# A change to a kernel

A Trainium2 kernel in raw Bass. Each change is traced through the code before it is run; then its result is given, and at the end why.

## The inputs

From the reference program:

~~~python
D_MODEL = 1024
BATCH = 1
SEQ = 256
DEPTH = 1
GRID_W = 64
CTX_LEN = 256
CHUNK = 64
GLA_HEADS = 4
GLA_DK = 64
GLA_DV = 128
GLA_GATE_RANK = 16
GLA_GATE_TAU = 16.0
RET_HEADS = 4
RET_DK = 128
RET_DV = 128
RET_GAMMA_EXP0 = 5
ROPE_BASE = 10000.0
N_EXPERTS = 16
EC_CAPACITY_FACTOR = 2
EXPERT_FF = 1408
N_ADA = 6
EPS = 1e-6
GLA_QK = GLA_HEADS * GLA_DK
GLA_V = GLA_HEADS * GLA_DV
RET_QK = RET_HEADS * RET_DK
RET_V = RET_HEADS * RET_DV
MIX_WIDTH = GLA_V + RET_V
IN_WIDTHS = (GLA_QK, GLA_QK, GLA_V, 2 * GLA_GATE_RANK, GLA_V, RET_QK, RET_QK, RET_V, RET_V)
IN_WIDTH = sum(IN_WIDTHS)
IN_SPLIT_POINTS = tuple(int(p) for p in np.cumsum(IN_WIDTHS)[:-1])
F32 = jnp.float32
DEPTH_2 = 2
D_MIX = D_MODEL
N_MIXERS = 4
GROUP_W = D_MIX // N_MIXERS
N_PARTS = 10
D_IN = N_PARTS * GROUP_W
CONV_A_K = 31
DIFF_HEADS = 4
DIFF_DQK = GROUP_W // (2 * DIFF_HEADS)
DIFF_DV = 2 * DIFF_DQK
ROPE_HALF = DIFF_DQK // 2
Q_BLOCK = 128
CHUNK_2 = 128
SG_GROUPS = 4
CONV_D_K = 3
def setup_inputs(seed=0):
    out = dict(first_inputs(seed))
    for name, value in second_inputs(seed + 1).items():
        if name != "x":
            out[name + "_2"] = value
    return out
def setup_inputs(seed=0):
    import zlib
    import numpy as np
    out = dict(_drawn_inputs(seed))
    spreads = {}
    factors = {'norm1_w': 4.676,
     'gla_gate_b': 5.121,
     'gla_norm_w': 8.0,
     'ret_norm_w': 7.799,
     'norm2_w': 5.976,
     'conv_a_b_2': 8.0,
     'ln_a_g_2': 7.263,
     'ln_a_b_2': 64.0,
     'lam_q1_2': 4.025,
     'lam_k1_2': 5.82,
     'lam_q2_2': 8.0,
     'lam_k2_2': 8.0,
     'subln_g_2': 7.027,
     'sg_ln_g_2': 7.622,
     'sg_ln_b_2': 64.0,
     'sg_b_2': 7.55,
     'norm2_g_2': 3.54}
    for name, (base, spread) in spreads.items():
        noise = np.random.default_rng([zlib.crc32(name.encode()), seed]).standard_normal(out[name].shape)
        drawn = base * np.exp(spread * noise) if base else spread * noise
        out[name] = jnp.asarray(drawn.astype(out[name].dtype))
    for name, factor in factors.items():
        out[name] = (out[name] * factor).astype(out[name].dtype)
    return out
~~~

## The kernel

This version passes the check below. Parts that the changes do not touch are left out, as marked.

~~~python
from contextlib import ExitStack
import numpy as np
import concourse.bass as bass
from concourse import mybir
F32 = mybir.dt.float32
F32R = mybir.dt.float32r
ACT = mybir.ActivationFunctionType
ALU = mybir.AluOpType
AX = mybir.AxisListType
P = 128
T = 256
N2 = 2 * T
D = 1024
KT = D // P
EPS = 1e-6
# ... lines 16 to 20 left out
E, CAP, FF = 16, 32, 1408
FT = FF // P
FQ = FF // 4
GW = 256
D_FF = 4096
DQ = 32
LAM_INIT = [0.8 - 0.6 * float(np.exp(-0.3 * l)) for l in range(2)]
EXP_CLAMP = 43.0
SLOT = 4096
# ... lines 30 to 97 left out
def build(nc, ap, out):
    with ExitStack() as ctx:
        TOTAL = 53003
        big = ctx.enter_context(nc.sbuf_tensor("big", [P, TOTAL], F32))
        PB = [ctx.enter_context(nc.psum_tensor(f"bank{i}", [P, 512], F32))[:, :] for i in range(8)]
        BIG_AT = nc.sbuf_base - 4 * TOTAL
        sems = {}
        def S(name):
            if name not in sems:
                sems[name] = ctx.enter_context(nc.semaphore(name))
            return sems[name]
# ... lines 109 to 115 left out
        def view(off, *dims, parts=slice(0, P)):
            n = 1
            for d in dims:
                n *= d
            a = big[parts, off:off + n]
            if len(dims) == 2:
                a = a.rearrange("p (a b) -> p a b", a=dims[0])
            if len(dims) == 3:
                a = a.rearrange("p (a b c) -> p a b c", a=dims[0], b=dims[1])
            if len(dims) == 4:
                a = a.rearrange("p (a b c d) -> p a b c d", a=dims[0], b=dims[1], c=dims[2])
            return a
        def pers_view(name, *dims):
            return view(PERS + names2[name][0], *dims)
        resid = pers_view("resid", KT, N2)
        h = pers_view("h", KT, N2)
        wr = pers_view("wr", KT, E)
        csil = pers_view("csil", 2, KT, 32)
        modv = pers_view("modv", 3, 48, 2)
        asc = pers_view("asc", 6, KT, 2)
        rs = pers_view("rs", N2)
        rm = pers_view("rm", 16)
        w_sq, eps_t = rm[:, 0:8], rm[:, 8:9]
# ... lines 139 to 144 left out
        def v0(name, *dims):
            return view(PERS + names2["v0"][0] + V0_AT[name][0], *dims)
        SW_AT = names2["cR"][0] + C2_N
        V2_BASE = SW_AT + 2 * 4 * P
        def v2(layer, name, *dims):
            return view(PERS + V2_BASE + layer * V2_N + V2_AT[name][0], *dims)
        assert C2_N + 2 * 4 * P + 2 * V2_N <= C1_N
        sgw = view(PERS + SW_AT, 2, 4, P)
        ident, ones, sel2 = c0("ident", P), c0("ones", P), c0("sel2", 2)
# ... lines 154 to 181 left out
        H_AT = PERS + names2["h"][0]
# ... lines 183 to 218 left out
        GLU_W, CX_W = T + 30, T + 2
        B4, b4_end = offsets([
# ... lines 221 to 225 left out
        qf, uf, sv = b4("qf", 2, T), b4("uf", 2, T), b4("sv", 2, GW)
# ... lines 227 to 229 left out
        cx = b4("cx", 2, 1, CX_W)
        Eb = b4("E", 2, 2, 512)
# ... lines 232 to 238 stand in the diff
        mix = h
        part2, dg = view(PERS + V2_BASE + 2 * V2_N, 256), view(PERS + V2_BASE + 2 * V2_N + 256, 2, P)
        assert V2_BASE - names2["cR"][0] + 2 * V2_N + 512 <= C1_N
# ... lines 242 to 258 left out
        C_TILES = [("A", "gate", 0), ("A", "gate", 1), ("D", "val", 0), ("D", "val", 1), ("A", "q", 0), ("A", "q", 1),
# ... lines 260 to 294 left out
        h_hi = [parts32r(f"h_hi{k}", 3 * SLOT + k * N2, N2) for k in range(KT)]
        h_lo = [parts32r(f"h_lo{k}", H_AT + k * N2, N2) for k in range(KT)]
# ... lines 297 to 349 left out
        def unit_done(layer, i, n):
            c, q = n // 4 % 2, n % 4
# ... lines 352 to 358 stand in the diff
            def link(ins):
                n[0] += 1
                ins.then_inc(S(name), 1)
                eng.wait_ge(S(name), n[0])
            return link
        def bc(a, axis, shape):
            return a.unsqueeze(axis).to_broadcast(shape)
# ... lines 366 to 386 left out
        class Tiles:
# ... lines 388 to 391 left out
                return len(self.owner) - 1
# ... lines 393 to 399 stand in the diff
            nf, nk = T, (T, N2)[layer]
            def fm(col, m, owner, dst, func, n=nf):
                return (P, n, False, col + m * P, None, owner, dst, func)
            out = [[fm(256, m, "A", tg[:, m, 0:nf], "sigmoid") for m in range(2)]
                   + [fm(0, m, "D", glu[:, m, 0:nf // T, 15:15 + T], ("times", tg[:, m, 0:nf], m)) for m in range(2)],
                   [fm(0, m, "A", tc[:, m, 0:nf], None) for m in range(2)]
                   + [fm(256, m, "D", cx[:, m, 0:nf // T, 1:1 + T], ("times", tc[:, m, 0:nf], m)) for m in range(2)],
                   [fm(0, m, "A", qf[:, m, 0:nf], None) for m in range(2)]
                   + [fm(256, m, "A", kf[:, m, 0:nk], None, nk) for m in range(2)],
                   [(P, nk, True, 0, None, "A", vt[:, m * nk // T:(m + 1) * nk // T, :], None) for m in range(2)]
                   + [fm(256, m, "A", uf[:, m, 0:nf], "gelu") for m in range(2)],
                   [(P, nf, True, 0, None, "A", sv[:, m * nf // T:(m + 1) * nf // T, :], "gelu") for m in range(2)]
                   + [fm(256, m, "A", bgf[:, m, 0:nf], None) for m in range(2)]]
            return out
# ... lines 414 to 418 left out
        for l_ in range(2):
            PROJ2_AT.append(at)
            at += sum(len(g) for g in proj2_tiles(l_))
            OUT2_AT.append(at)
            at += KT
# ... lines 424 to 430 stand in the diff
            return sum(t[5] == "D" for g in groups for t in g)
        D_TILES_AFTER_OUT = [n_d(proj1_tiles()) + 1 + KT + sum(n_d(proj2_tiles(x)) + KT for x in range(l_ + 1))
                             for l_ in range(2)]
        A_TILES_BEFORE = [n_a(proj1_tiles()), n_a(proj1_tiles()) + n_a(proj2_tiles(0))]
# ... lines 435 to 450 left out
        def _(sp):
# ... lines 452 to 489 left out
            sp.wait_ge(S("tile_in"), PROJ1_END[-1] + KT)
            wg, wu = ap["w_exp_gate"], ap["w_exp_up"]
            wd = ap["w_exp_down"][0].rearrange("e (p t) n -> e p t n", t=FT)
            for n in range(12 * E):
                i, q = n // 12, n % 12
                if n >= 6:
                    sp.wait_ge(S("moe_used"), n - 5)
                if q < 8:
                    dst, src = moe_slot(n % 6, 2, FF), wg[i, q] if q < 4 else wu[i, q - 4]
                else:
                    a, b = DOWN_T[q - 8]
                    dst, src = moe_slot(n % 6, b - a, D), wd[i][:, a:b, :]
                if n in (2, 4, 5):
                    late = {2: 21, 4: 22, 5: 23}[n]
                    sp.wait_ge(S("ada_ps"), late - 1)
                    ada_load(late)
                sp.dma_start(dst, src).then_inc(S(f"moe_full{n % 6}"), 16)
# ... lines 507 to 515 stand in the diff
                mlp_loads.append([used[s] + (3, 2, 2, 0)[s] for s in range(4)])
                def part_load(q):
                    load(q % 3, slot(q % 3, KT, 512),
                         ap["w_in_2"][layer, q] if q < 5 else ap["w_out_2"][layer, q - 5],
                         units_split(layer, 4 * (q + 1)))
                def mlp_load(i, x):
                    s, c = MLP_SLOT[x], x % 2
                    dst, src = (slot(s, KT, 512), w1[2 * i + c]) if x < 2 else (slot(s, 4, D), w2[2 * i + c])
                    load(MLP_SEM[x], dst, src, (S("w_lo_ready"), b + 16 * i + 4 * (x + 1)))
                def halves(first, last):
# ... lines 526 to 553 stand in the diff
            pool.dma_start(wgz, ap["wgz"]).then_inc(S("gate_in"), 16)
            pool.dma_start(gw[0:33, :], ap["gw"]).then_inc(S("gate_in"), 16)
# ... lines 556 to 558 left out
            pool.dma_start(resid[:, :, T:N2], ap["ctx2T"]).then_inc(S("second_in"), 16)
# ... lines 560 to 564 left out
            pool.dma_start(big[:, at:at + 2 * V2_N], ap["v2"]).then_inc(S("second_in"), 16)
# ... lines 566 to 585 left out
            for layer in range(2):
                for n, j in enumerate(POOL_UNITS):
# ... lines 588 to 594 stand in the diff
                                                 ALU.mult)
                        i_.then_inc(S("x_scaled"), 1)
                        pool.wait_ge(S("x_scaled"), 1)
                        G.tensor_tensor(resid[:, :, 0:T], resid[:, :, 0:T], bc(rs[:, T:N2], 1, [P, KT, T]), ALU.mult) \
                            .then_inc(S("x_in2"), 1)
        @block.tensor
        def _(pe):
# ... lines 602 to 606 left out
            def mm(o, l, r, start=True, stop=True):
                return nc.tensor.matmul(o, l, r, start=start, stop=stop)
# ... lines 609 to 640 left out
            def ada_step(*chunks):
                ada_columns()
                for i in chunks:
                    ada_rows(i)
            def norm_sums(k, n):
                sq = sq_out if ROLLED.get(k) == "out" else h
                for t in range(KT):
                    if k == 3:
                        pe.wait_ge(S("sq_a"), SQ_AT[k] + (2 * t + 2 if t < 4 else t + 5))
                    else:
                        pe.wait_ge(S("sq_a"), SQ_AT[k] + (t + 1 if k else min(t + 1, 4)))
                    if k in (0, 3) and t >= 4:
                        pe.wait_ge(S("sq_d"), t - 3 + (4 if k else 0))
                    m = mm(PB[SS_BANK[k]][:, 0:n], ones, sq[:, t, 0:n], t == 0, t == KT - 1)
                m.then_inc(S("ss"), 1)
# ... lines 656 to 701 left out
                    q = tiles.add("D")
# ... lines 703 to 872 left out
            pe.wait_ge(S("tile_out_D"), tiles.owner.count("D"))
# ... lines 874 to 1108 left out
            pe.wait_ge(S("acc_done"), 2 * E)
# ... lines 1110 to 1116 stand in the diff
                    else:
                        pe.wait_ge(S("ln_in"), 2 * layer + 4)
                    for m_ in range(2):
# ... lines 1120 to 1124 left out
                def unit_product(j, n, tok_major, owner):
                    t = tiles.add(owner)
# ... lines 1127 to 1132 stand in the diff
                            a = (j % 2 * n // GW + x) * P
# ... lines 1134 to 1142 left out
                def pair_begin(j, owner):
# ... lines 1144 to 1146 left out
                    for sem, count in units_split(layer, j + 2):
                        pe.wait_ge(sem, count)
                    return ts
                def pair_product(j, ts, k, h_before, first, last):
                    pe.wait_ge(S("h_split"), h_before + 1)
                    for x, t in enumerate(ts):
                        m = split_product(PB[t % 4][:, 0:nf], w_parts(j + x, k), (h_hi[k][:, 0:nf], h_lo[k][:, 0:nf]),
                                          first, last)
# ... lines 1155 to 1166 stand in the diff
                    pe.wait_ge(S("ada2_part"), n + 1)
                    for q in range(2):
                        m = mm(PB[7][:, 256 + 4 * n + 2 * q:258 + 4 * n + 2 * q], part2[:, q * P:(q + 1) * P], sel2)
                    m.then_inc(S("ada2_cols"), 1)
                def ada_step(n):
# ... lines 1172 to 1177 stand in the diff
                        mm(PB[4], c2("rot2", P), qf[:, :, 0:T]).then_inc(S("rope2_ps"), 1)
                        mm(PB[5], c2("rot2", P), kf[:, :, 0:T]).then_inc(S("rope2_ps"), 1)
                    for x, (_, n, tok_major, _, _, owner, _, _) in enumerate(group):
# ... lines 1181 to 1184 left out
                                pair_product(0, ts, k, KT + 24 * layer + k, k == 0, k == KT - 1)
# ... lines 1186 to 1192 stand in the diff
                units = attn_units(layer)
                u0 = UNIT_AT[layer]
                def scores(u):
                    s_, qt, hh = units[u]
                    if u >= 2:
                        pe.wait_ge(S("exp_done"), u0 + u - 1)
# ... lines 1199 to 1203 left out
                def weigh_values(u):
                    s_, qt, hh = units[u]
                    pe.wait_ge(S("wt_ready"), u0 + u + 1)
# ... lines 1207 to 1209 left out
                    m.then_inc(S("pv_ps"), 1)
# ... lines 1211 to 1239 left out
                pe.wait_ge(S("exp_done"), u0 + len(units))
# ... lines 1241 to 1246 left out
                pe.wait_ge(S("osq_ready"), layer + 2)
                mm(PB[4], c2("ones64", P), tc).then_inc(S("oss_ps"), 1)
                for x in range(2, KT):
                    pair_product(20, ts, MIX_ORDER[x], hb + x, False, x == KT - 1)
                for q in range(2, KT):
# ... lines 1252 to 1258 stand in the diff
                    for c in range(2):
                        for q in range(4):
# ... lines 1261 to 1263 left out
                            pe.wait_ge(S("w_lo_ready"), b + 16 * i + n + 1 + (paired and n == 0))
                            pe.wait_ge(S("h1_relu"), 32 * layer + 8 * i + n + 1 + (paired and n == 0))
                            for k in range(KT):
                                if paired and n == 0:
                                    pe.wait_ge(S("h_split"), hb + k + 1)
                                for x in range(2 if paired and n == 0 else 1):
                                    m = split_product(PB[q + x][:, 0:nf], w_parts(n + x, k),
# ... lines 1271 to 1276 stand in the diff
                            n = 8 + 4 * c + dt // 2
# ... lines 1278 to 1292 left out
        def _(act):
# ... lines 1294 to 1303 left out
            def norm_sqrt(k, n):
                A(rm[:, 9:10], eps_t, ACT.Sqrt)
                act.wait_ge(S("ss"), SS_AT[k] + 1)
                A(rs[:, 0:n], PB[SS_BANK[k]][:, 0:n], ACT.Sqrt, bias=eps_t, scale=1.0 / D).then_inc(S("rms"), 1)
# ... lines 1308 to 1366 left out
                        i_.then_inc(S("tile_out_A"), 1)
# ... lines 1368 to 1433 left out
                act.wait_ge(S("tile_out_D"), n_d(proj1_tiles()) + 1 + mt + 1)
# ... lines 1435 to 1492 left out
            def ctx_step(step):
                for x, base in enumerate((C_SQ1, C_SQ2)):
# ... lines 1495 to 1503 left out
                    if step in (base + 3, base + 4):
                        for t in range(4 * (step - base - 3), 4 * (step - base - 2)):
                            act.wait_ge(S("c_hs"), KT * x + t + 1)
                            A(c_h[:, t, :], c_h[:, t, :], ACT.Identity,
                              bias=modv[:, 1, 24 * x + t, 1:2]).then_inc(S("c_h"), 1)
# ... lines 1509 to 1526 left out
                if step == C_LN + 2:
                    act.wait_ge(S("ln_out"), 1)
                    for m_ in range(2):
                        i_ = A(c_mix[:, m_, :], c_tg[:, m_, :], ACT.Silu, bias=v2(0, "lab", 2)[:, m_:m_ + 1],
                               scale=v2(0, "lag", 2)[:, m_:m_ + 1])
# ... lines 1532 to 1552 left out
            FUNC = {None: ACT.Copy, "silu": ACT.Silu, "gelu": ACT.Gelu_apprx_tanh, "sigmoid": ACT.Sigmoid}
            for layer in range(2):
                nf = T
                k0 = 3 + 2 * layer
                def ada2_out(n):
                    act.wait_ge(S("ada2_used"), n + 1)
                    if n:
                        act.wait_ge(S("ada2_cols"), n)
                    A(part2[:, 0:256], PB[7][:, 0:256], ACT.Copy).then_inc(S("ada2_part"), 1)
# ... lines 1562 to 1570 left out
                def h_high(tiles_):
                    for k in tiles_:
                        A(h_hi[k][:, 0:nf], h[:, k, 0:nf], ACT.Copy).then_inc(S("h_hi_ready"), 1)
                for j in range(NWB):
                    w_high(j)
                if layer == 0:
# ... lines 1577 to 1585 stand in the diff
                    for M, N, tok_major, _, _, owner, dst, func in group:
                        j = n - PROJ2_AT[layer]
                        if owner == "A":
                            act.wait_ge(S("tile_in"), n + 1)
                            src = PB[n % 4][0:M, 0:N]
# ... lines 1591 to 1605 stand in the diff
                    act.wait_ge(S("amax"), u0 + u + 1)
                    if u >= 2:
                        act.wait_ge(S("wt_ps"), u0 + u - 1)
                    for comp in range(2):
                        i_ = A(Eb[:, u % 2, comp, :], PB[2 * (u % 2) + comp], ACT.Exp,
                               bias=s4[:, 16 + 2 * (u % 2) + comp:17 + 2 * (u % 2) + comp],
                               accum_out=s4[:, 20 + 2 * (u % 2) + comp:21 + 2 * (u % 2) + comp])
                    i_.then_inc(S("exp_done"), 1)
                exps(0)
                for u, (s_, qt, hh) in enumerate(units):
# ... lines 1616 to 1619 left out
                    if u == 7:
                        act.wait_ge(S("ln_var"), layer + 2)
                        A(rs[:, 0:nf], rs[:, 0:nf], ACT.Sqrt).then_inc(S("ln_std"), 1)
                    act.wait_ge(S("wt_ps"), u0 + u + 1)
                    if u >= 2:
                        act.wait_ge(S("pv_ps"), u0 + u - 1)
                    A(WT[:, u % 2, :], PB[4], ACT.Copy).then_inc(S("wt_ready"), 1)
                    if layer == 0 and len(ADA_AT_UNIT[u]) > 1:
                        ada2_out(ADA_AT_UNIT[u][1])
# ... lines 1629 to 1647 stand in the diff
                for q in range(KT):
# ... lines 1649 to 1655 stand in the diff
                        c, q = n // 4, n % 4
# ... lines 1657 to 1660 left out
                        if n < 12 or not last:
                            m, r = (n + NWB) % 16, i + (n >= 12)
                            if m % 4 == 0:
# ... lines 1664 to 1671 stand in the diff
                        if n < 8:
                            act.wait_ge(S("h1_sq"), 32 * layer + 8 * i + n + 1)
                            A(h1_hi[c][:, q, 0:nf], h1[:, c, q, 0:nf], ACT.Copy).then_inc(S("h1_hi_ready"), 1)
# ... lines 1675 to 1680 left out
        def _(dve):
# ... lines 1682 to 1685 left out
            def tt(o, a, b, op):
                return V.tensor_tensor(o, a, b, op)
            def norm_apply(k, n, first=0, last_=KT):
                rstd = rs
# ... lines 1690 to 1698 stand in the diff
                        i_ = V.scalar_tensor_tensor(h[:, t, 0:T], resid[:, t, 0:T], asc[:, a, t, 0:1], rstd[:, 0:T],
# ... lines 1700 to 1718 left out
            def norm_rest(k, n):
                dve.wait_ge(S("rms"), SS_AT[k] + 1)
                link(V.reciprocal(rs[:, 0:n], rs[:, 0:n]))
                return norm_apply(k, n)
            TAPS_AT = [0]
            d_out = [n_d(proj1_tiles()) + 1 + KT]
# ... lines 1725 to 1738 left out
            def scales(*sets, first=0, last=KT):
                for k in sets:
                    layer, w, row = NORM_SETS[k]
                    i_ = V.scalar_tensor_tensor(asc[:, k, first:last, :], modv[:, layer, row + first:row + last, :], 1.0,
                                                bc(v0("norms", 8, KT)[:, w, first:last], 2, [P, last - first, 2]),
                                                ALU.add, ALU.mult)
                link(i_)
# ... lines 1746 to 1768 left out
                            .then_inc(S("tile_out_D"), 1)
# ... lines 1770 to 1773 left out
                    V.tensor_copy(gz[0:32, :], PB[n % 4][0:32, 0:N2]).then_inc(S("tile_out_D"), 1)
# ... lines 1775 to 1903 left out
                                       ALU.mult, ALU.add).then_inc(S("tile_out_D"), 1)
# ... lines 1905 to 2045 left out
                    V.tensor_copy(c_s4[:, 56:57], c_s4[:, 0:1]).then_inc(S("ln_in"), 1)
# ... lines 2047 to 2108 left out
                    c_taps(c_cx, c_tc, v2(0, "cdw", 2, 3), x, None)
# ... lines 2110 to 2138 left out
            for layer in range(2):
                nf, ns = T, 1
                k0 = 3 + 2 * layer
                def w_low(j):
# ... lines 2143 to 2145 left out
                    tt(proj_split(w_lo, j), proj_unit(layer, j) if j < 28 else w_unit(j - 28),
                       proj_split(w_hi, j).bitcast(F32), ALU.subtract).then_inc(S("w_lo_ready"), 1)
# ... lines 2148 to 2154 left out
                if layer == 0:
                    dve.wait_ge(S("ss"), SS_AT[3] + 1)
                    link(V.tensor_scalar(rs[:, T:N2], PB[4][:, 0:T], EPS / D, EPS * EPS, ALU.mult, ALU.add))
                    V.scalar_tensor_tensor(rs[:, 0:T], PB[4][:, T:N2], 1.0 / D, rs[:, T:N2], ALU.mult, ALU.add) \
                        .then_inc(S("rr_var"), 1)
                    norm_rest(3, T)
# ... lines 2161 to 2167 stand in the diff
                link(tt(s4[:, 24:56].rearrange("p (a b) -> p a b", a=1), lam[:, 0:1, 0, :], lam[:, 0:1, 1, :], ALU.mult))
                link(V.reduce_sum(s4[:, 0:1], s4[:, 24:56], AX.X))
                link(tt(s4[:, 24:56].rearrange("p (a b) -> p a b", a=1), lam[:, 1:2, 0, :], lam[:, 1:2, 1, :], ALU.mult))
                V.reduce_sum(s4[:, 1:2], s4[:, 24:56], AX.X).then_inc(S("lam_in"), 1)
# ... lines 2172 to 2176 left out
                def taps(src, acc, w, first, last, bias):
                    for x in range(first, last):
                        for m in range(2):
                            win, sc = src[:, m, 0, x:x + T], w[:, m, x:x + 1]
                            if x:
                                dve.wait_ge(S("taps"), TAPS_AT[0] - 1)
                                i_ = V.scalar_tensor_tensor(acc[:, m, :], win, sc, acc[:, m, :], ALU.mult, ALU.add)
                            elif bias is not None:
                                i_ = V.tensor_scalar(acc[:, m, :], win, sc, bias[:, m:m + 1], ALU.mult, ALU.add)
                            else:
                                i_ = V.tensor_scalar(acc[:, m, :], win, sc, None, ALU.mult)
                            i_.then_inc(S("taps"), 1)
                            TAPS_AT[0] += 1
                def conv_a(first, last):
                    taps(glu, acca, v2(layer, "caw", 2, 31), first, min(last, 31), v2(layer, "cab", 2))
                for g, group in enumerate(proj2_tiles(layer)[:2]):
                    for x, (M, N, _, _, _, owner, dst, func) in enumerate(group):
                        if owner == "D":
                            dve.wait_ge(S("tile_in"), n + 1)
                            dve.wait_ge(S("tile_out_A"), a_out)
                            tt(dst, PB[n % 4][0:M, 0:N].rearrange("p (s t) -> p s t", s=ns),
                               func[1].rearrange("p (s t) -> p s t", s=ns), ALU.mult).then_inc(S("tile_out_D"), 1)
# ... lines 2199 to 2203 left out
                        if g:
                            if x == 0:
                                dve.wait_ge(S("tile_out_D"), d_out[0])
# ... lines 2207 to 2213 stand in the diff
                    link(tt(t2, PB[4 + x][:, :].rearrange("p (a b) -> p a b", a=2), bc(c2("sin2", T), 1, [P, 2, T]), ALU.mult))
                    link(tt(src[:, :, 0:T], src[:, :, 0:T], bc(c2("cos2", T), 1, [P, 2, T]), ALU.mult))
                    i_ = tt(src[:, :, 0:T], src[:, :, 0:T], t2, ALU.add)
# ... lines 2217 to 2240 stand in the diff
                w_low(19 + NWB)
                units = attn_units(layer)
                u0 = UNIT_AT[layer]
                def maxima(u):
                    dve.wait_ge(S("asc_ps"), u0 + u + 1)
                    for comp in range(2):
                        c_ = 16 + 2 * (u % 2) + comp
# ... lines 2248 to 2264 stand in the diff
                            i_ = V.scalar_tensor_tensor(acca[:, m_, 0:nf], PB[5][:, 0:nf], -1.0 / GW, acca[:, m_, 0:nf],
                                                        ALU.mult, ALU.add)
                        link(i_)
                        tt(ln_sq[:, :, 0:nf], acca[:, :, 0:nf], acca[:, :, 0:nf], ALU.mult).then_inc(S("ln_in"), 1)
                    if u == 4:
                        dve.wait_ge(S("tile_out_A"), A_TILES_BEFORE[layer] + n_a(proj2_tiles(layer)))
                        dve.wait_ge(S("taps"), TAPS_AT[0])
                        tt(mix[:, 6:8, 0:nf], accd[:, :, 0:nf], bgf[:, :, 0:nf], ALU.mult).then_inc(S("yd_ready"), 1)
# ... lines 2273 to 2302 left out
                tt(mix[:, 4:6, 0:nf], mix[:, 4:6, 0:nf], uf[:, :, 0:nf], ALU.mult).then_inc(S("yc_ready"), 1)
                h_low(2)
                h_low(3)
                dve.wait_ge(S("o_rms"), layer + 1)
# ... lines 2307 to 2319 left out
                for dt in range(KT):
# ... lines 2321 to 2335 stand in the diff
                        dve.wait_ge(S("h1_relu"), 32 * layer + 8 * i + n + 1 + 4)
# ... lines 2337 to 2343 left out
                def h1_low(i, n):
                    c, q = n // 4, n % 4
# ... lines 2346 to 2353 stand in the diff
                            dve.wait_ge(S("w_hi_ready"), split_no(layer, 28) + 16 * i + n + NWB + 1)
                            tt(round_split(w_lo, m), w_unit(m), round_split(w_hi, m).bitcast(F32), ALU.subtract) \
# ... lines 2356 to 2358 left out
                with dve.Fori(0, 3) as i:
# ... lines 2360 to 2366 stand in the diff
    def fm(a):
# ... lines 2368 to 2375 left out
    norms = [I["norm1_w"][0], I["norm2_w"][0], I["final_norm_w"], I["norm1_g_2"][0], I["norm1_g_2"][1],
             I["norm2_g_2"][0], I["norm2_g_2"][1], I["final_g_2"]]
    bada = [I["b_ada"][0], I["ada_b_2"][0], I["ada_b_2"][1]]
# ... lines 2379 to 2403 left out
    ada, halves, ffs = range(0, 6 * D, 512), range(0, D, 512), range(0, D_FF, 512)
# ... lines 2405 to 2441 left out
~~~

## The check

Each version is built for the chip and then run in the instruction-level simulator with its race detector on. The run must end, and the outputs must be finite and agree with the reference within bounds. A version can fail by a data race, a semaphore race, a deadlock, NaN or inf, wrong values, a read of memory that it has not written, or a refusal by the build. The simulator fills memory that was never written with NaN and refuses most reads of bytes that still belong to an earlier tile.

## Change 1, to the kernel above

~~~diff
--- before.py
+++ after.py
@@ -232,7 +232,9 @@
         acca, accd = tg, tc
         ln_sq = view(B4["glu"][0], 2, T)
         sv_sq = view(B4["cx"][0], 2, GW)
-        ada2 = [view(B4["ada2"][0] + n * KT * 256, KT, 256) for n in range(2)]
+        ada2 = [view(B4["ada2"][0] + n * KT * 256, KT, 256) for n in range(2)] + [view(B4["E"][0] + 1024, KT, 256)]
+        assert B4["WT"][0] + 1024 == B4["E"][0] + 1024 + KT * 256
+        sv_dev = view(B4["E"][0] + 512, 2, GW)
         rope_t = view(B4["E"][0], 2, T)
         WT = b4("WT", 2, 512)
         s4 = b4("s4", 64)
@@ -352,7 +354,7 @@
             if n < 8:
                 return S(f"h1_ps{c}"), 16 * layer + 4 * i + q + 2
             return S(f"y_ps{c}"), 32 * layer + 8 * i + 2 * q + 2 + 9
-        MIX_ORDER = [6, 7, 0, 1, 4, 5, 2, 3]
+        MIX_ORDER = [6, 7, 4, 5, 0, 1, 2, 3]
         mlp_loads = []
         def linker(eng, name):
             n = [0]
@@ -393,7 +395,7 @@
             def emptied(self, n):
                 o = self.owner[n]
                 return S("tile_out_" + o), sum(1 for x in self.owner[:n + 1] if x == o)
-        NORMS = [(0, 0, N2), (1, 1, T), (None, 2, T), (2, 3, T), (3, 5, T), (4, 4, N2), (5, 6, T), (None, 7, T)]
+        NORMS = [(0, 0, N2), (1, 1, T), (None, 2, T), (2, 3, T), (3, 5, T), (4, 4, T), (5, 6, T), (None, 7, T)]
         SPLIT_NORM = {0: 0, 3: 1, 4: 2, 5: 3, 6: 4}
         H_SPLIT_AT = {0: 0, 3: KT, 4: 3 * KT, 5: 4 * KT, 6: 6 * KT}
         def proj2_tiles(layer):
@@ -424,7 +426,10 @@
         def attn_units(layer):
             return [(0, qt, hh) for qt in range(2) for hh in range(4)]
         UNIT_AT = [8, 16]
-        ADA_AT_UNIT = [[10, 11], [12, 13], [14, 15], [16, 17], [18, 19], [20, 21], [22], [23]]
+        ADA_AT_UNIT = [[14], [15], [16], [17, 18], [19], [20], [21, 22], [23]]
+        ADA2_BUF = [n % 3 if n < 12 else n % 2 for n in range(24)]
+        def ada2_round(n):
+            return ADA2_BUF[:n].count(ADA2_BUF[n])
         def n_a(groups):
             return sum(t[5] == "A" for g in groups for t in g)
         def n_d(groups):
@@ -507,9 +512,10 @@
             for s in range(3):
                 freed[s] = (S("moe_used"), 12 * E - 4 + s)
             def ada2_load(n):
-                if n >= 2:
-                    sp.wait_ge(S("ada2_used"), n - 1)
-                sp.dma_start(ada2[n % 2], ap["ada_half"][n]).then_inc(S(f"ada2_full{n % 2}"), 16)
+                b = ADA2_BUF[n]
+                if ada2_round(n):
+                    sp.wait_ge(S("ada2_used"), max(x for x in range(n) if ADA2_BUF[x] == b) + 1)
+                sp.dma_start(ada2[b], ap["ada_half"][n]).then_inc(S(f"ada2_full{b}"), 16)
             for layer in range(2):
                 b = dve_split(layer, 28)
                 w1, w2 = ap["mlp_w1_2"][layer], ap["mlp_w2_2"][layer]
@@ -526,28 +532,32 @@
                     if layer == 0:
                         for n in range(first, last):
                             ada2_load(n)
-                for q in range(3):
-                    part_load(q)
+                part_load(0)
                 if layer == 0:
                     sp.wait_ge(S("c_used"), 92)
-                halves(0, 2)
+                halves(0, 3)
+                part_load(1)
+                part_load(2)
+                halves(3, 5)
                 for q in range(3, 7):
                     part_load(q)
-                    halves(2 * q - 4, 2 * q - 2)
+                    halves(2 * q - 1, 2 * q + 1)
                 mlp_load(0, 0)
-                halves(10, 13)
+                halves(13, 14)
                 mlp_load(0, 2)
-                halves(13, 24)
+                halves(14, 24)
                 sp.wait_ge(S("mix2_ready"), layer + 1)
+                sp.wait_ge(S("ya_ready"), layer + 1)
                 mlp_load(0, 3)
                 mlp_load(0, 1)
                 for i in range(1, 4):
                     for x in range(4):
                         mlp_load(i, x)
                 freed[3] = None
-            sp.wait_ge(S("final"), 1)
-            sp.dma_start(out, resid[:, :, 0:T]).then_inc(S("stored"), 16)
-            sp.wait_ge(S("stored"), 16)
+            for q in range(4):
+                sp.wait_ge(S("final"), 2 * q + 2)
+                sp.dma_start(out[:, 2 * q:2 * q + 2, :], resid[:, 2 * q:2 * q + 2, 0:T]).then_inc(S("stored"), 16)
+            sp.wait_ge(S("stored"), 64)
         @block.gpsimd
         def _(pool):
             pool.wait_ge(S("ada_ps"), ADA_FIRST)
@@ -588,7 +598,7 @@
                     pool.wait_ge(S("w_hi_ready"), split_no(layer, j + 1))
                     G.tensor_tensor(proj_split(w_lo, j), proj_unit(layer, j), proj_split(w_hi, j).bitcast(F32), ALU.subtract) \
                         .then_inc(S("w_lo_pool"), 1)
-                    if n == 0 and layer == 0:
+                    if j == 19 and layer == 0:
                         pool.wait_ge(S("r1_ready"), 1)
                         for t in range(KT):
                             i_ = G.tensor_scalar(resid[:, t, 0:T], resid[:, t, 0:T], v0("norms", 8, KT)[:, 2, t:t + 1], None,
@@ -1110,7 +1120,7 @@
             for layer in range(2):
                 nf = T
                 k0 = 3 + 2 * layer
-                norm_sums(k0, N2)
+                norm_sums(k0, N2 if layer == 0 else T)
                 def layer_norm_sums(r):
                     if r == 0:
                         pe.wait_ge(S("ln_in"), 2 * layer + 3)
@@ -1127,6 +1137,8 @@
                     bank_free(t)
                     for sem, count in units_split(layer, unit_tiles(j)):
                         pe.wait_ge(sem, count)
+                    if n == N2:
+                        pe.wait_ge(S("cx_split"), KT)
                     o = PB[t % 4]
                     if tok_major:
                         for x in range(n // GW):
@@ -1155,12 +1167,12 @@
                         if last:
                             m.then_inc(S("tile_in"), 1)
                 def ada_rows(n):
-                    pe.wait_ge(S(f"ada2_full{n % 2}"), 16 * (n // 2 + 1))
+                    pe.wait_ge(S(f"ada2_full{ADA2_BUF[n]}"), 16 * (ada2_round(n) + 1))
                     if n:
                         pe.wait_ge(S("ada2_part"), n)
                     for kk in range(2):
                         for g in range(4):
-                            m = mm(PB[7][32 * g:32 * g + 32, 0:256], csil[:, 1, 2 * g + kk, :], ada2[n % 2][:, 2 * g + kk, :],
+                            m = mm(PB[7][32 * g:32 * g + 32, 0:256], csil[:, 1, 2 * g + kk, :], ada2[ADA2_BUF[n]][:, 2 * g + kk, :],
                                    kk == 0, kk == 1)
                     m.then_inc(S("ada2_used"), 1)
                 def ada_cols(n):
@@ -1172,6 +1184,9 @@
                     if n:
                         ada_cols(n - 1)
                     ada_rows(n)
+                if layer == 0:
+                    ada_step(0)
+                    ada_step(1)
                 for g, group in enumerate(proj2_tiles(layer)):
                     if g == 4:
                         pe.wait_ge(S("tile_out_A"), A_TILES_BEFORE[layer] + n_a(proj2_tiles(layer)[:3]))
@@ -1186,7 +1201,10 @@
                         elif j > 1:
                             unit_product(j, n, tok_major, owner)
                         if layer == 0 and j % 2:
-                            ada_step(j // 2)
+                            ada_step(2 + j // 2)
+                if layer == 0:
+                    ada_step(12)
+                    ada_step(13)
                 for x in ("A", "D"):
                     pe.wait_ge(S("tile_out_" + x), tiles.owner.count(x))
                 pe.wait_ge(S("qk2_ready"), layer + 1)
@@ -1252,7 +1270,10 @@
                     unit_product(20 + q, nf, False, "D")
                 norm_sums(k0 + 1, nf)
                 if layer == 0:
-                    pe.wait_ge(S("mod_out"), 7)
+                    for k in range(KT):
+                        pe.wait_ge(S("cx_sq"), k + 1)
+                        m = mm(PB[5][:, 0:T], ones, h[:, k, T:N2], k == 0, k == KT - 1)
+                    m.then_inc(S("cx_ss"), 1)
                 b = dve_split(layer, 28)
                 hb = KT + 24 * layer + 2 * KT
                 def mlp_pe(i, paired):
@@ -1271,6 +1292,9 @@
                                                       (h_hi[k][:, 0:nf], h_lo[k][:, 0:nf]), k == 0, k == KT - 1)
                                     if k == KT - 1:
                                         m.then_inc(S(f"h1_ps{c}"), 1)
+                    if layer == 0 and paired:
+                        pe.wait_ge(S("mod_out"), 7)
+                        pe.wait_ge(S("cx_std"), 1)
                     for c in range(2):
                         pe.wait_ge(S("h1_ready"), 32 * layer + 8 * i + 4 * c + 4)
                         for dt in range(KT):
@@ -1577,9 +1601,11 @@
                     A(rm[:, 9:10], eps_t, ACT.Sqrt)
                     act.wait_ge(S("rr_var"), 1)
                     A(rs[:, 0:T], rs[:, 0:T], ACT.Sqrt).then_inc(S("rms"), 1)
+                    ada2_out(0)
                     A(rs[:, T:N2], PB[4][:, 0:T], ACT.Sqrt, bias=eps_t, scale=1.0 / D).then_inc(S("r1_std"), 1)
+                    ada2_out(1)
                 else:
-                    norm_sqrt(k0, N2)
+                    norm_sqrt(k0, T)
                 norm_high(k0)
                 n = PROJ2_AT[layer]
                 for group in proj2_tiles(layer):
@@ -1591,15 +1617,24 @@
                             if tok_major:
                                 src = src.rearrange("p (t n) -> p t n", n=GW)
                             scale = float(DQ) ** -0.5 if j in (8, 9) else 1.0
-                            A(dst, src, FUNC[func], scale=scale).then_inc(S("tile_out_A"), 1)
+                            total = s4[:, 8 + j - 16:9 + j - 16] if j in (16, 17) else None
+                            A(dst, src, FUNC[func], scale=scale, accum_out=total).then_inc(S("tile_out_A"), 1)
                         w_high(j + NWB)
                         if layer == 0 and j % 2:
-                            ada2_out(j // 2)
+                            ada2_out(2 + j // 2)
                         n += 1
+                act.wait_ge(S("tile_out_A"), A_TILES_BEFORE[layer] + n_a(proj2_tiles(layer)))
+                link(A(s4[:, 10:12], s4[:, 8:10], ACT.Copy, scale=-1.0 / GW))
+                for m_ in range(2):
+                    i_ = A(sv_dev[:, m_, :], sv[:, m_, :], ACT.Square, bias=s4[:, 10 + m_:11 + m_],
+                           accum_out=s4[:, 12 + m_:13 + m_])
+                link(i_)
+                A(s4[:, 12:14], s4[:, 12:14], ACT.Sqrt, bias=eps_t, scale=1.0 / GW).then_inc(S("sv_std"), 1)
+                if layer == 0:
+                    ada2_out(12)
+                    ada2_out(13)
                 act.wait_ge(S("lam_in"), layer + 2)
                 A(s4[:, 2:4], s4[:, 0:2], ACT.Exp).then_inc(S("lam_exp"), 1)
-                act.wait_ge(S("sv_var"), layer + 2)
-                A(s4[:, 12:12 + nf // P], s4[:, 12:12 + nf // P], ACT.Sqrt).then_inc(S("sv_std"), 1)
                 units = attn_units(layer)
                 u0 = UNIT_AT[layer]
                 def exps(u):
@@ -1629,19 +1664,18 @@
                     if u == 5:
                         act.wait_ge(S("yd_ready"), layer + 1)
                         h_high(MIX_ORDER[:2])
+                act.wait_ge(S("pv_ps"), u0 + len(units))
+                A(tc, PB[6][:, :].rearrange("p (a b) -> p a b", a=2), ACT.Square).then_inc(S("osq_ready"), 1)
+                act.wait_ge(S("yc_ready"), layer + 1)
+                h_high(MIX_ORDER[2:4])
+                act.wait_ge(S("oss_ps"), layer + 2)
+                A(rs, PB[4], ACT.Sqrt, bias=eps_t, scale=1.0 / 64).then_inc(S("o_rms"), 1)
                 act.wait_ge(S("ln_out"), layer + 2)
                 for m_ in range(2):
                     i_ = A(mix[:, m_, 0:nf], acca[:, m_, 0:nf], ACT.Silu,
                            bias=v2(layer, "lab", 2)[:, m_:m_ + 1], scale=v2(layer, "lag", 2)[:, m_:m_ + 1])
                 i_.then_inc(S("ya_ready"), 1)
-                act.wait_ge(S("pv_ps"), u0 + len(units))
-                A(tc, PB[6][:, :].rearrange("p (a b) -> p a b", a=2), ACT.Square).then_inc(S("osq_ready"), 1)
-                A(rm[:, 9:10], eps_t, ACT.Sqrt)
                 act.wait_ge(S("ya_ready"), layer + 1)
-                h_high(MIX_ORDER[2:4])
-                act.wait_ge(S("oss_ps"), layer + 2)
-                A(rs, PB[4], ACT.Sqrt, bias=eps_t, scale=1.0 / 64).then_inc(S("o_rms"), 1)
-                act.wait_ge(S("yc_ready"), layer + 1)
                 h_high(MIX_ORDER[4:6])
                 act.wait_ge(S("mix2_ready"), layer + 1)
                 h_high(MIX_ORDER[6:])
@@ -1649,7 +1683,12 @@
                     w_high(20 + q + NWB)
                     act.wait_ge(S("tile_out_D"), D_TILES_AFTER_OUT[layer] - KT + q + 1)
                     A(sq_out[:, q, 0:nf], resid[:, q, 0:nf], ACT.Square).then_inc(S("sq_a"), 1)
+                    if layer == 0:
+                        A(h[:, q, T:N2], resid[:, q, T:N2], ACT.Square).then_inc(S("cx_sq"), 1)
                 norm_sqrt(k0 + 1, nf)
+                if layer == 0:
+                    act.wait_ge(S("cx_ss"), 1)
+                    A(rs[:, T:N2], PB[5][:, 0:T], ACT.Sqrt, bias=eps_t, scale=1.0 / D).then_inc(S("cx_std"), 1)
                 norm_high(k0 + 1)
                 def mlp_round(i, last):
                     for n in range(16):
@@ -1664,8 +1703,11 @@
                                 s = MLP_SEM[m // 4]
                                 act.wait_ge(S(f"slot_full{s}"), 16 * (mlp_loads[layer][s] + 1) + r * 16)
                             A(round_split(w_hi, m), w_unit(m), ACT.Copy).then_inc(S("w_hi_ready"), 1)
+                        if n < 8 and last and layer == 0:
+                            act.wait_ge(S("cx_scaled"), n + 1)
+                            A(h_hi[n][:, T:N2], h[:, n, T:N2], ACT.Identity, bias=modv[:, 2, n, 1:2]).then_inc(S("cx_hi"), 1)
                         if n >= 12 and last:
-                            nx = N2 if layer == 0 else T
+                            nx = T
                             for dt in (2 * q, 2 * q + 1):
                                 act.wait_ge(S("y_out"), 64 * layer + 56 + dt + 1 + 4)
                                 A(h[:, dt, 0:nx], resid[:, dt, 0:nx], ACT.Square).then_inc(S("sq_a"), 1)
@@ -1690,9 +1732,10 @@
                 a, w, _ = NORMS[k]
                 if a is None:
                     for t in range(KT):
-                        i_ = V.scalar_tensor_tensor(resid[:, t, 0:n], resid[:, t, 0:n],
-                                                    v0("norms", 8, KT)[:, w, t:t + 1], rstd[:, 0:n], ALU.mult, ALU.mult)
-                    return i_
+                        V.scalar_tensor_tensor(resid[:, t, 0:n], resid[:, t, 0:n],
+                                               v0("norms", 8, KT)[:, w, t:t + 1], rstd[:, 0:n], ALU.mult, ALU.mult) \
+                            .then_inc(S("final"), 1)
+                    return None
                 layer, _, row = NORM_SETS[a]
                 if k not in SPLIT_NORM:
                     for t in range(KT):
@@ -2161,7 +2204,7 @@
                     dve.wait_ge(S("r1_std"), 1)
                     V.reciprocal(rs[:, T:N2], rs[:, T:N2]).then_inc(S("r1_ready"), 1)
                 else:
-                    norm_rest(k0, N2)
+                    norm_rest(k0, T)
                 w_low(2)
                 w_low(3)
                 lam = v2(layer, "lam", 2, 2, DQ)
@@ -2207,7 +2250,10 @@
                             conv_a(2 * x, 2 * x + 2)
                 for j in range(8, 16):
                     w_low(j + NWB)
-                    conv_a(2 * j - 8, 2 * j - 6)
+                    if layer == 0:
+                        conv_a(2 * j - 8, 2 * j - 6)
+                    else:
+                        conv_a(3 * j - 16, 3 * j - 13)
                 for x, src in enumerate((qf, kf)):
                     dve.wait_ge(S("rope2_ps"), 2 * layer + x + 1)
                     t2 = rope_t
@@ -2217,24 +2263,16 @@
                     if x == 0:
                         link(i_)
                         w_low(16 + NWB)
-                        conv_a(24, 27)
                 i_.then_inc(S("qk2_ready"), 1)
                 w_low(17 + NWB)
-                conv_a(27, 31)
-                dve.wait_ge(S("taps"), TAPS_AT[0])
-                V.tensor_copy(s4[:, 56:57], s4[:, 0:1]).then_inc(S("ln_in"), 1)
+                def conv_a_done():
+                    dve.wait_ge(S("taps"), TAPS_AT[0])
+                    V.tensor_copy(s4[:, 56:57], s4[:, 0:1]).then_inc(S("ln_in"), 1)
+                if layer:
+                    conv_a_done()
                 nt = nf // P
-                svv, sv_t = sv[:, 0:nt, :], rope_t
-                dve.wait_ge(S("tile_out_A"), A_TILES_BEFORE[layer] + n_a(proj2_tiles(layer)[:4]) + 2)
-                dve.wait_ge(S("qk2_ready"), layer + 1)
-                link(V.reduce_sum(s4[:, 8:8 + nt], svv, AX.X))
-                link(V.tensor_scalar(s4[:, 8:8 + nt], s4[:, 8:8 + nt], 1.0 / GW, None, ALU.mult))
-                link(tt(svv, svv, bc(s4[:, 8:8 + nt], 2, [P, nt, GW]), ALU.subtract))
+                svv = sv[:, 0:nt, :]
                 w_low(18 + NWB)
-                link(tt(sv_t, svv, svv, ALU.mult))
-                link(V.reduce_sum(s4[:, 12:12 + nt], sv_t, AX.X))
-                V.tensor_scalar(s4[:, 12:12 + nt], s4[:, 12:12 + nt], 1.0 / GW, EPS, ALU.mult, ALU.add) \
-                    .then_inc(S("sv_var"), 1)
                 dve.wait_ge(S("lam_exp"), layer + 2)
                 link(tt(s4[:, 4:5], s4[:, 3:4], s4[:, 2:3], ALU.subtract))
                 link(V.tensor_scalar(s4[:, 4:5], s4[:, 4:5], LAM_INIT[layer], None, ALU.subtract))
@@ -2248,17 +2286,26 @@
                         i_ = V.reduce_max(s4[:, c_:c_ + 1], PB[2 * (u % 2) + comp], AX.X, negate=True)
                     i_.then_inc(S("amax"), 1)
                 def mixer_step(u):
+                    if u < 3 and layer == 0:
+                        conv_a(24 + 3 * u, 27 + 3 * u)
+                        if u == 2:
+                            conv_a_done()
                     if u == 0:
+                        dve.wait_ge(S("tile_out_D"), d_out[0])
+                        taps(cx, accd, v2(layer, "cdw", 2, 3), 0, 1, None)
                         dve.wait_ge(S("sv_std"), layer + 2)
                         link(V.reciprocal(s4[:, 12:12 + nt], s4[:, 12:12 + nt]))
-                        link(tt(svv, svv, bc(s4[:, 12:12 + nt], 2, [P, nt, GW]), ALU.mult))
-                        dve.wait_ge(S("tile_out_D"), d_out[0])
-                        taps(cx, accd, v2(layer, "cdw", 2, 3), 0, 1, None)
                     if u == 1:
                         taps(cx, accd, v2(layer, "cdw", 2, 3), 1, 3, None)
-                        link(tt(svv, svv, bc(v2(layer, "sglng", GW), 1, [P, nt, GW]), ALU.mult))
+                        for m_ in range(nt):
+                            i_ = V.scalar_tensor_tensor(sv[:, m_, :], sv[:, m_, :], s4[:, 10 + m_:11 + m_],
+                                                        v2(layer, "sglng", GW), ALU.add, ALU.mult)
+                        link(i_)
                     if u == 2:
-                        tt(svv, svv, bc(v2(layer, "sglnb", GW), 1, [P, nt, GW]), ALU.add).then_inc(S("svn_ready"), 1)
+                        for m_ in range(nt):
+                            i_ = V.scalar_tensor_tensor(sv[:, m_, :], sv[:, m_, :], s4[:, 12 + m_:13 + m_],
+                                                        v2(layer, "sglnb", GW), ALU.mult, ALU.add)
+                        i_.then_inc(S("svn_ready"), 1)
                     if u == 3:
                         dve.wait_ge(S("ln_ps"), 2 * layer + 3)
                         for m_ in range(2):
@@ -2321,15 +2368,17 @@
                     dve.wait_ge(S("tile_in"), n + dt + 1)
                     add_residual(dt, PB[(n + dt) % 4], 16).then_inc(S("tile_out_D"), 1)
                     d_out[0] += 1
-                    if dt == 0 and layer == 0:
-                        dve.wait_ge(S("ada2_cols"), 24)
-                        tt(modv[:, 2, :, :], PB[7][:, 256:352].rearrange("p (a b) -> p a b", b=2),
-                           bc(v0("bada", 3, 48)[:, 2, :], 2, [P, 48, 2]), ALU.add).then_inc(S("mod_out"), 1)
-                        dve.wait_ge(S("mod_out"), 7)
-                        scales(4, 5)
                     w_low(20 + dt + NWB)
                 dve.wait_ge(S("tile_out_D"), d_out[0])
                 norm_rest(k0 + 1, nf)
+                if layer == 0:
+                    dve.wait_ge(S("cx_std"), 1)
+                    V.reciprocal(rs[:, T:N2], rs[:, T:N2])
+                    dve.wait_ge(S("ada2_cols"), 24)
+                    tt(modv[:, 2, :, :], PB[7][:, 256:352].rearrange("p (a b) -> p a b", b=2),
+                       bc(v0("bada", 3, 48)[:, 2, :], 2, [P, 48, 2]), ALU.add).then_inc(S("mod_out"), 1)
+                    dve.wait_ge(S("mod_out"), 7)
+                    scales(4, 5)
                 def take_unit(i, n):
                     c, q = n // 4 % 2, n % 4
                     if n < 8:
@@ -2346,8 +2395,18 @@
                     dve.wait_ge(S("h1_hi_ready"), 32 * layer + 8 * i + n + 1)
                     tt(h1_lo[c][:, q, 0:nf], h1[:, c, q, 0:nf], h1_hi[c][:, q, 0:nf].bitcast(F32), ALU.subtract) \
                         .then_inc(S("h1_ready"), 1)
+                def context_low(k):
+                    dve.wait_ge(S("cx_hi"), k + 1)
+                    V.scalar_tensor_tensor(h_lo[k][:, T:N2], h[:, k, T:N2], modv[:, 2, k, 1:2],
+                                           h_hi[k][:, T:N2].bitcast(F32), ALU.add, ALU.subtract).then_inc(S("cx_split"), 1)
                 def mlp_round(i, last):
                     for n in range(16):
+                        if last and layer == 0 and n < 9:
+                            if n:
+                                context_low(n - 1)
+                            if n < 8:
+                                V.scalar_tensor_tensor(h[:, n, T:N2], resid[:, n, T:N2], asc[:, 4, n, 1:2], rs[:, T:N2],
+                                                       ALU.mult, ALU.mult).then_inc(S("cx_scaled"), 1)
                         take_unit(i, n)
                         if n < 12 or not last:
                             m = (n + NWB) % 16
@@ -2360,7 +2419,7 @@
                     mlp_round(i, False)
                 mlp_round(3, True)
                 dve.wait_ge(S("y_out"), 64 * (layer + 1) + 4)
-            norm_rest(7, T).then_inc(S("final"), 1)
+            norm_rest(7, T)
     return
 def pack_inputs(inputs):
     I = {k: np.asarray(v) for k, v in inputs.items()}
~~~

### Trace

1. Hunks in order.
- ada2 gains a third buffer over E[1024:2048] and WT; sv_dev sits at E[512:1024].
- MIX_ORDER puts 4,5 ahead of 0,1.
- NORMS[5] shrinks to T.
- ADA_AT_UNIT, ADA2_BUF and ada2_round are new or changed.
- SP: ada2_load, load order, a `ya_ready` wait, and a four-part store.
- Pool: the resid scaling moves to j == 19.
- PE: norm_sums width, a `cx_split` wait, ada_step shifted by two, context sums in PB[5], `mod_out`/`cx_std` waits before the y products.
- ACT: ada2_out shifts, accum_out into s4[8:10], sv statistics, the post-attention order, cx squares, cx_std, cx_hi.
- DVE: per-tile `final`, norm_rest width, conv_a split, sv normalisation, context scaling and lows.

2. Third buffer. KT*256 = 2048 floats, so it spans E+1024..E+3072; the assert makes that the end of WT. It holds n = 2,5,8,11. Who writes those bytes next? `exps(1)` writes Eb[:,1], and WT is written later, both on ACT. ACT runs `ada2_out(11)` at j=19 (2+9), and that waits `ada2_used` 12, so PE has finished reading. rope_t uses 0..512 and sv_dev 512..1024, both disjoint. Before the first load, SP waits `c_used` 92. Earlier users of E/WT are in left-out lines.

3. Rounds. n=0,1,2 have round 0. n=5: buffer 2, round 1, waits `ada2_used` 3, PE waits full2 ≥ 32. n=12: buffer 0 after 0,3,6,9, round 4, waits used 10, PE waits 80. n=13: after 1,4,7,10, round 4, waits 11. n=14: buffer 0, round 5, waits 13. n=23 waits 22. Each buffer has its own semaphore with one load in flight, as the Trainium skill's DMA page asks, since a shared count can be filled by another transfer's engines.

4. Can SP's order block? halves(3,5) wait used 1 and 2, given by ada_step(0) and (1), which precede the projections. halves(5,7) wait 3 and 4 (after j=1, j=3). halves(9,11) wait 7 and 8 (j=9, j=11). halves(11,13) wait 9 and 10 (j=13, j=15). ada_step(11) at j=19 needs load 11, which needs only used 9.

5. Load 13 stands behind mlp_load(0,0). ACT now runs `ada2_out(13)` before `lam_exp`, and DVE waits `lam_exp` before `w_low(19+NWB)`. Would mlp_load(0,0) need that split? The base loads (3,2,2,0) give slot 1 to part 4, units 16..19, and slot 2 to part 5, units 20..23. If x=0 is slot 1 and NWB is 4, it needs unit 19, split by DVE at j=15 or by Pool, before the wait. The separate halves(13,14) ahead of mlp_load(0,2) fits slot 2 coming later. MLP_SLOT and NWB are left out.

6. ada chain on PE/ACT. ada_step(12) needs part 12, from ada2_out(11). ada2_out(12) needs used 13 and cols 12, and ada_step(12) gives both. Units then consume 14, 15, 16, 17/18, 19, 20, 21/22, 23: all 24 indices once.

7. sv statistics. Group 4 has j=16,17 for sv, so accum_out goes to s4[8], s4[9]. After the tile_out_A wait, s4[10:12] = -sum/GW, linked. Square with that bias accumulates into 12,13; the link on the second also covers the first on a FIFO engine. Sqrt(x/GW + eps) raises `sv_std`. DVE then takes the reciprocal, (sv - mean)*g, link, times rstd plus b. That equals the old formula. Columns 16..23 and 24..56 stay apart. Operands are SBUF [P,1] scalars, legal for both engines. `sv_var` loses its increment and its ACT wait together.

8. conv_a. Layer 0: taps 0..7 in the group loop, 8..23 for j=8..15, then 24-26, 27-29, 30. Layer 1: 8-10 at j=8 up to 29-30 at j=15. All 31 in both. The cdw taps interleave, but each accumulating tap waits TAPS_AT-1, so its own accumulator's previous tap is done. In layer 0 `ln_in` is raised at u=2, before DVE's `ln_ps` wait at u=3. Where PE calls layer_norm_sums(0) is left out; a call too early could block, but no printed line shows it.

9. Post-attention order. ACT now writes all of rs (`o_rms`) without first waiting `ln_out`. Could DVE still read rs[:,0:T] for the layer norm? In the old order h_low(2) needed ya, hence ln_out, and h_low(2) directly follows the `yc_ready` line; so ln_out was issued before `yc_ready`. ACT waits `yc_ready` before `o_rms`, and DVE is FIFO, so the read is ordered. Silu on acca comes later, and SP's new `ya_ready` wait protects acca from the MLP load. PE indexes k by MIX_ORDER[x], so the permutation is consistent.

10. Pool's delayed read of rs[:, T:N2] against that `o_rms` write. Pool waits r1_ready, but its end is signalled by `x_in2`, whose waiter is unseen. If a later Pool unit exists, its w_lo_pool feeds PE's waits before `oss_ps`; otherwise the order rests on x_in2. POOL_UNITS is left out, so this stays open as a risk; so does whether 19 is in it.

11. Context path. h_lo aliases h, but layer 0's products use only 0:T of it. PE waits `cx_std` and `mod_out` before the first y products, which covers banks 5 and 7. DVE's bare reciprocal of rs precedes the `mod_out` increment that DVE waits on, so later readers see it.

12. Last MLP round. n=0: DVE scales tile 0; ACT waits cx_scaled 1, writes h_hi[0][:,T:N2]. n=1: DVE waits cx_hi 1, writes low 0, scales 1. n=8: low 7. For the context tiles ACT iteration n needs only DVE's scaling at n, which stands before take_unit(n); DVE at n needs ACT's n-1. No cycle. The low is h + shift - hi, in place elementwise. cx_split reaches 8 = KT, and PE waits that for n == N2, layer 1 only. H_SPLIT_AT steps by KT per norm, unaffected by the width. ACT's later squares cover 0:T, leaving T:N2 alone.

13. Final. Eight increments; SP waits 2, 4, 6, 8, then stored 64. norm_apply(2) is not called in the printed path, so `final` starts at 0. norm_rest(7) returns None and nothing is chained.

14. Weighing. Every printed chain closes. The riskiest new access is the ACT overwrite of rs, closed for the layer norm by `act.wait_ge(S("yc_ready"), layer + 1)`; Pool's late read and the earlier owner of E/WT depend on unseen lines and would be races. The forecast is a pass.

Verdict before the run: it passes the check (chance of passing: 72 in 100).

### Result

The version passed the check.

## Why change 1 passed

A near version failed with a data race:

~~~text
RaceCondition: Single-core race (core 0)
WRITE(big) without proper synchronization with prior op READ(big) which is Activation instruction #444, but this WRITE is only synchronized with Activation instructions through #443. The current op is SDMA packets on HWDGE queue of SP (qSPDynamicHW) engines 0,1,2,3,4,5,6,7,8,9,10,11,12,13,14,15 (#262 on engine 0).
Prior Instruction I-11285 : ACT Activation wait:S[ln_out]>=2 out=[dt.float32@big_set+42312:[[53003, 128], [1, 256]]] in=[dt.float32@big_set+26624:[[53003, 128], [1, 256]], dt.float32@big_set+48685:[[53003, 128], [1, 1]], dt.float32@big_set+48683:[[53003, 128], [1, 1]], 0] func=ActivationFunctionType.Silu 
[cut]
~~~

From that version to this one:

~~~diff
--- before.py
+++ after.py
@@ -548,4 +548,5 @@
                 halves(14, 24)
                 sp.wait_ge(S("mix2_ready"), layer + 1)
+                sp.wait_ge(S("ya_ready"), layer + 1)
                 mlp_load(0, 3)
                 mlp_load(0, 1)
@@ -1623,4 +1624,5 @@
                             ada2_out(2 + j // 2)
                         n += 1
+                act.wait_ge(S("tile_out_A"), A_TILES_BEFORE[layer] + n_a(proj2_tiles(layer)))
                 link(A(s4[:, 10:12], s4[:, 8:10], ACT.Copy, scale=-1.0 / GW))
                 for m_ in range(2):
~~~

The change moves the Silu that reads `acca` from just after the attention units to after `o_rms`. `acca` is `tg`, and the next MLP weights are loaded over it. The loads `mlp_load(0, 3)` and `mlp_load(0, 1)` had in the near version, as the printed wait just before them, only `sp.wait_ge(S("mix2_ready"), layer + 1)`; the body of `load` is left out.

In the kernel before the change ACT issued both Silus before the Square that raises `osq_ready` and before `o_rms`, so a wait on `mix2_ready` likely covered them through the attention output. After the move that chain ends at an ACT instruction before the Silu.

The near version's message shows exactly this: an SDMA write on the SP queue against a READ by Activation #444, a Silu with `wait:S[ln_out]>=2`, while the write was ordered with Activation only through #443. The line `sp.wait_ge(S("ya_ready"), layer + 1)` closes it, because the second Silu increments `ya_ready` on completion, and ACT is a strict FIFO.

The rule, that an overwrite by DMA must be synchronized with the completion of an engine's last read of those bytes, is drawn from the message; the skill's DMA page says that any semaphore wait sits on the issuing sequencer.

The second differing line, `act.wait_ge(S("tile_out_A"), ...)` before the s4 Copy, orders the read of accumulated sums. The cut message does not name it.

On a chip. No chip run of this version is shown, and a pass in the simulator leaves that open.

The trace in hindsight. The forecast was right. Step 9 reached the deciding line: "SP's new `ya_ready` wait protects acca from the MLP load", which the near version's message confirms. Step 14 nonetheless named the `rs` overwrite as the riskiest access, and the near version's run broke at `acca` instead.

False: step 12's "H_SPLIT_AT steps by KT per norm". The printed table is 0, KT, 3*KT, 4*KT, 6*KT, so two of its steps are 2*KT; that it does not depend on the width stands. Step 8's tap counts recount correctly, 8-10 through 29-30 in layer 1.

Steps 2, 5, 8 and 10 rested on left-out lines: the earlier owners of E and WT, `MLP_SLOT` and `NWB`, the call of `layer_norm_sums`, and `POOL_UNITS`. The pass settles these for the simulator: no race, and no deadlock.

To carry over. When a reader of a buffer is moved later on its engine, find each DMA that overwrites the buffer and check that its wait still covers the reader's completion, not an earlier instruction of that engine.
